# A change to a kernel

A Trainium2 kernel in raw Bass. Each change is traced through the code before it is run; then its result is given, and at the end why.

## The inputs

From the reference program:

~~~python
D_MODEL = 1024
BATCH = 1
SEQ = 1024
DEPTH = 1
N_MIXERS = 2
MLA_HEADS = 16
Q_LORA = 384
KV_LORA = 256
QK_NOPE = 64
QK_ROPE = 32
V_HEAD = 64
ROPE_THETA = 10000.0
Q_BLOCK = 128
MLA_IN = Q_LORA + KV_LORA + QK_ROPE
POOL_WINDOWS = (2, 4, 8, 16)
POOL_GROUPS = len(POOL_WINDOWS)
POOL_GROUP_DIM = D_MODEL // POOL_GROUPS
MOE_GROUPS = 4
EXPERTS_PER_GROUP = 8
N_EXPERTS = MOE_GROUPS * EXPERTS_PER_GROUP
MOE_TOP_K = 2
EXPERT_FF = D_MODEL // 4
DN_ALPHA = (2.0 * DEPTH) ** 0.25
DN_BETA = (8.0 * DEPTH) ** -0.25
LN_EPS = 1e-5
RMS_EPS = 1e-6
N_MLA_LAYERS = (DEPTH + N_MIXERS - 1) // N_MIXERS
N_POOL_LAYERS = DEPTH // N_MIXERS
kernel_name = 'hybrid_mla_pool_hmoe_deepnorm_adaln'
_drawn_inputs = setup_inputs
def setup_inputs(seed: int = 0) -> dict:
    key = jax.random.key(seed)
    ks = jax.random.split(key, 24)
    f32 = jnp.float32
    def nrm(k, shape, scale):
        return jax.random.normal(k, shape, f32) * scale
    offsets = jax.random.randint(ks[2], (BATCH, 1), 0, 1024, dtype=jnp.int32)
    positions = (offsets + jnp.arange(SEQ, dtype=jnp.int32)[None, :]).astype(jnp.int32)
    return {
        'x': nrm(ks[0], (BATCH, SEQ, D_MODEL), 1.0),
        'c': nrm(ks[1], (BATCH, D_MODEL), 1.0),
        'positions': positions,
        'w_mod': nrm(ks[3], (DEPTH, D_MODEL, 6 * D_MODEL), 0.5 * D_MODEL ** -0.5),
        'b_mod': nrm(ks[4], (DEPTH, 6 * D_MODEL), 0.01),
        'ln_g': 1.0 + nrm(ks[5], (DEPTH, 2, D_MODEL), 0.02),
        'ln_b': nrm(ks[6], (DEPTH, 2, D_MODEL), 0.01),
        'w_in': nrm(ks[7], (N_MLA_LAYERS, D_MODEL, MLA_IN), D_MODEL ** -0.5),
        'q_norm_g': 1.0 + nrm(ks[8], (N_MLA_LAYERS, Q_LORA), 0.02),
        'kv_norm_g': 1.0 + nrm(ks[9], (N_MLA_LAYERS, KV_LORA), 0.02),
        'w_uq': nrm(ks[10], (N_MLA_LAYERS, Q_LORA, MLA_HEADS * (QK_NOPE + QK_ROPE)), Q_LORA ** -0.5),
        'w_ukv': nrm(ks[11], (N_MLA_LAYERS, KV_LORA, MLA_HEADS * (QK_NOPE + V_HEAD)), KV_LORA ** -0.5),
        'w_o': nrm(ks[12], (N_MLA_LAYERS, MLA_HEADS * V_HEAD, D_MODEL), DN_BETA * (MLA_HEADS * V_HEAD) ** -0.5),
        'w_pool': nrm(ks[13], (N_POOL_LAYERS, POOL_GROUPS, POOL_GROUP_DIM, POOL_GROUP_DIM), DN_BETA * POOL_GROUP_DIM ** -0.5),
        'pool_scale': 1.0 + nrm(ks[14], (N_POOL_LAYERS, D_MODEL), 0.1),
        'w_group_router': nrm(ks[15], (DEPTH, D_MODEL, MOE_GROUPS), D_MODEL ** -0.5),
        'b_group_router': nrm(ks[16], (DEPTH, MOE_GROUPS), 0.01),
        'w_expert_router': nrm(ks[17], (DEPTH, D_MODEL, N_EXPERTS), D_MODEL ** -0.5),
        'b_expert_router': nrm(ks[18], (DEPTH, N_EXPERTS), 0.01),
        'w_gate': nrm(ks[19], (DEPTH, N_EXPERTS, D_MODEL, EXPERT_FF), D_MODEL ** -0.5),
        'w_up': nrm(ks[20], (DEPTH, N_EXPERTS, D_MODEL, EXPERT_FF), D_MODEL ** -0.5),
        'w_down': nrm(ks[21], (DEPTH, N_EXPERTS, EXPERT_FF, D_MODEL), DN_BETA * EXPERT_FF ** -0.5),
    }
def setup_inputs(seed=0):
    import zlib
    import numpy as np
    out = dict(_drawn_inputs(seed))
    spreads = {}
    factors = {'b_mod': 4.036,
     'ln_b': 3.02,
     'q_norm_g': 8.0,
     'kv_norm_g': 6.839,
     'b_group_router': 7.327,
     'b_expert_router': 5.462}
    for name, (base, spread) in spreads.items():
        noise = np.random.default_rng([zlib.crc32(name.encode()), seed]).standard_normal(out[name].shape)
        drawn = base * np.exp(spread * noise) if base else spread * noise
        out[name] = __import__('jax').numpy.asarray(drawn.astype(out[name].dtype))
    for name, factor in factors.items():
        out[name] = (out[name] * factor).astype(out[name].dtype)
    return out
~~~

## The kernel

This version passes the check below. Parts that the changes do not touch are left out, as marked.

~~~python
from contextlib import ExitStack
import numpy as np
import concourse.bass as bass
from concourse import mybir
F32, F32R, BF16, I32, U32 = mybir.dt.float32, mybir.dt.float32r, mybir.dt.bfloat16, mybir.dt.int32, mybir.dt.uint32
ALU = mybir.AluOpType
ACT = mybir.ActivationFunctionType
AX = mybir.AxisListType
P = 128
D = 1024
S = 1024
T = S // P
KD = D // P
H = 16
QL, KVL, NOPE, ROPE, VH = 384, 256, 64, 32, 64
HR = ROPE // 2
ZW = QL + KVL + ROPE
QH = NOPE + ROPE
KVH = NOPE + VH
G, EPG = 4, 8
E = G * EPG
FF = 256
TOPK = 2
TILES_MAX = E + TOPK * S // P
LOOP_TABLE = TILES_MAX + 4
# ... lines 26 to 35 left out
def build_trunk(nc, x, c, positions, w_mod, b_mod, ln_g, ln_b, w_in, q_norm_g, kv_norm_g, w_uq, w_ukv, w_o,
# ... lines 37 to 41 left out
    with ctx:
        def sb(name, shape, dt=F32):
            return ctx.enter_context(nc.sbuf_tensor(name, shape, dt))
        def sem(name):
            return ctx.enter_context(nc.semaphore(name))
        PS = ctx.enter_context(nc.psum_tensor("banks", [P, 8, 512], F32))
# ... lines 48 to 55 left out
        reg_x = region("reg_x", T * D)
# ... lines 57 to 59 left out
        reg_lat = region("reg_lat", 5 * D)
        reg_work = region("reg_work", 11264)
        reg_klo = region("reg_klo", 2 * S)
        x_tok = reg_x[:].rearrange("p (t d) -> p t d", t=T)
# ... lines 64 to 67 left out
        acc = reg_mod[:]
# ... lines 69 to 73 left out
        at = [0]
# ... lines 75 to 78 left out
        win_sb = work(KD * ZW).rearrange("p (k n) -> p k n", k=KD)
        MOD_BUFS = 4
        mod_w = [reg_up[:, i * 2 * D:(i + 1) * 2 * D] for i in range(MOD_BUFS)]
# ... lines 82 to 84 left out
        k_rot = work(T * ROPE).rearrange("p (t r) -> p t r", t=T)
        rope_k = work(4 * T * HR).rearrange("p (a t r) -> p a t r", a=4, t=T)
        at[0] = 0
        work(4 * S)
        kT_hi = [parts_at(f"kT_hi{i}", "reg_work", i * S, [P, S]) for i in range(2)]
# ... lines 90 to 96 left out
        probs = [work(S) for _ in range(2)]
        pT = [work(S).rearrange("p (b q) -> p b q", b=T) for _ in range(2)]
        at[0] = 0
        work(2 * D)
        oT_hi = [parts_at(f"oT_hi{i}", "reg_work", i * D, [P, KD, P]) for i in range(2)]
        oT_lo = [parts_at(f"oT_lo{i}", "reg_mod", i * D, [P, KD, P]) for i in range(2)]
        wo_hi = parts_at("wo_hi", "reg_up", 0, [P, KD, D])
        wo_lo = parts_at("wo_lo", "reg_x", 0, [P, KD, D])
        h2T = work(D).rearrange("p (k q) -> p k q", k=KD)
# ... lines 106 to 109 left out
        at[0] = 0
# ... lines 111 to 114 left out
        sil = [work(FF) for _ in range(2)]
# ... lines 116 to 127 stand in the diff
        wdn = [reg_mod[:, KD * 2 * FF:KD * 2 * FF + 2 * D].rearrange("p (k n) -> p k n", k=2),
               reg_up[:, KD * 2 * FF:KD * 2 * FF + 2 * D].rearrange("p (k n) -> p k n", k=2)]
        y_at = [reg_x[:, i * D:(i + 1) * D] for i in range(8)] + [reg_up[:, i * D:(i + 1) * D] for i in range(8)]
        ya, yb = y_at[0::2], y_at[1::2]
        ident = sb("ident", [P, P])
# ... lines 133 to 137 left out
        iota_row = sb("iota_row", [P, P])
        iota_tiles = sb("iota_tiles", [P, T])
        row_id = sb("row_id", [P, TOPK * T])
        freq = sb("freq", [P, HR])
        c_col = sb("c_col", [P, KD])
# ... lines 143 to 165 left out
        w_rt = sb("w_rt", [P, KD, G + E])
        b_rt = sb("b_rt", [P, G + E])
        logits = sb("logits", [P, T, G + E])
# ... lines 169 to 184 left out
        wts = sb("wts", [P, TOPK, T])
# ... lines 186 to 188 left out
        tile_end = sb("tile_end", [P, E])
# ... lines 190 to 193 left out
        slot_w = sb("slot_w", [P, LOOP_TABLE])
        past = sb("past", [P, LOOP_TABLE])
        slot_in = sb("slot_in", [P, TOPK, T])
        slot_dv = sb("slot_dv", [P, TOPK, T])
        idx_f = sb("idx_f", [P, LOOP_TABLE])
        idx_u = sb("idx_u", [P, LOOP_TABLE], U32)
# ... lines 200 to 213 stand in the diff
        c_ready = sem("c_ready")
        ld_win = sem("ld_win")
        ld_up = sem("ld_up")
# ... lines 217 to 222 left out
        z_out = sem("z_out")
# ... lines 224 to 228 left out
        znT_out = sem("znT_out")
        ang_done = sem("ang_done")
        trig_done = sem("trig_done")
        krot_done = sem("krot_done")
        krT_done = sem("krT_done")
        krT_out = sem("krT_out")
        krT_lo = sem("krT_lo")
# ... lines 236 to 238 left out
        oT_rest = sem("oT_rest")
# ... lines 240 to 253 left out
        ld_ln2 = sem("ld_ln2")
        ld_xs = [sem(f"ld_xs{i}") for i in range(2)]
        oT_done = sem("oT_done")
        oT_out = sem("oT_out")
        yo_done = sem("yo_done")
        yo_used = sem("yo_used")
# ... lines 260 to 265 left out
        h2T_out = sem("h2T_out")
        lg_done = sem("lg_done")
        lg_out = sem("lg_out")
        rt_exp_in = sem("rt_exp_in")
        rt_exp = sem("rt_exp")
        member_done = sem("member_done")
# ... lines 272 to 278 stand in the diff
        ld_gu = [sem(f"ld_gu{i}") for i in range(2)]
# ... lines 280 to 309 left out
        PROJ = 8
# ... lines 311 to 318 stand in the diff
            sp.dma_start(w_rt[:, :, 0:G], w_gr[0].rearrange("(k p) n -> p k n", p=P)).then_inc(ld_small, 16)
# ... lines 320 to 341 stand in the diff
            sp.dma_start(wuq_sb, w_uq[0].rearrange("(k p) n -> p k n", p=P)).then_inc(ld_up, 16)
            sp.dma_start(wukv_sb, w_ukv[0].rearrange("(k p) n -> p k n", p=P)).then_inc(ld_up, 16)
# ... lines 344 to 346 left out
            sp.dma_start(Ga, ln_g[0, 0:1, :].broadcast_to([P, D])).then_inc(ld_ln, 16)
            sp.dma_start(Ba, ln_b[0, 0:1, :].broadcast_to([P, D])).then_inc(ld_ln, 16)
            for t in range(T):
                if t >= 2:
                    sp.wait_ge(std_in, t - 1)
                sp.dma_start(xs[t % 2], x_t[:, t, :]).then_inc(ld_xs[t % 2], 16)
# ... lines 353 to 357 left out
            sp.wait_ge(tiles_known, 1)
# ... lines 359 to 367 left out
            def refill(i, b, both):
# ... lines 369 to 373 left out
                sp.wait_ge(ye_done, i * 2 + (b + 1))
# ... lines 375 to 384 stand in the diff
            with sp.Fori(0, rounds_less) as i:
                for b in range(2):
# ... lines 387 to 392 stand in the diff
                    sp.dma_start(dst[t], y_rows[a * S + t * P:a * S + (t + 1) * P, :]).then_inc(ld_y[t], 16)
# ... lines 394 to 398 left out
        def _(pe):
            def mm(o, a, b, start, stop):
                return nc.tensor.matmul(o, a, b, start=start, stop=stop, skip_group_check=True)
            pe.wait_ge(consts, 1)
            def xT_group(g):
                half, k = g // KD, g % KD
                pe.wait_ge(ld_x[half], 16)
# ... lines 406 to 413 left out
            pe.wait_ge(mod_done, KD)
# ... lines 415 to 419 left out
            pe.wait_ge(ld_win, 16)
            pe.wait_ge(xT_out, KD)
            def z_tile(t):
                b = 2 * (t % 2)
                if t >= 2:
                    pe.wait_ge(z_out, t - 1)
                for lo, hi in ((0, 512), (512, ZW)):
                    for k in range(KD):
                        ins = mm(PS[:, b + lo // 512, 0:hi - lo], hT[:, k, t * P:(t + 1) * P],
                                 win_sb[:, k, lo:hi], k == 0, k == KD - 1)
                ins.then_inc(z_done, 1)
            def zn_tile(t):
                pe.wait_ge(zn_done, t + 1)
                if t >= 1:
                    pe.wait_ge(znT_out, t)
                for j in range(5):
                    bank, off = (4, j) if j < 3 else (5, j - 3)
                    ins = nc.tensor.transpose(PS[:, bank, off * P:(off + 1) * P], zs[t % 2][:, j * P:(j + 1) * P], ident[:])
                ins.then_inc(znT_done, 1)
            z_tile(0)
# ... lines 440 to 456 stand in the diff
                return mm(o, a_lo, b_hi, False, stop)
# ... lines 458 to 463 stand in the diff
                    pe.wait_ge(proj_out, hn * PROJ + m)
                    if m == 0 or m > 4:
                        pe.wait_ge(lo_out, hn * 4 + max(m - 4, 0))
                half = m % 2
                if m < 2:
                    for t in range(4):
                        for k in range(3):
                            ins = mm(PS[:, bank, t * QH:(t + 1) * QH], qlatT[:, k, (half * 4 + t) * P:(half * 4 + t + 1) * P],
                                     wuq_sb[:, k, bass.ds(hn * QH, QH)], k == 0, k == 2)
                elif m < 4:
                    for t in range(4):
                        for k in range(2):
                            ins = mm(PS[:, bank, t * KVH:(t + 1) * KVH], kvlatT[:, k, (half * 4 + t) * P:(half * 4 + t + 1) * P],
                                     wukv_sb[:, k, bass.ds(hn * KVH, KVH)], k == 0, k == 1)
                elif m < 6:
                    pe.sem_inc(k_turn, 1)
                    for t in range(4):
                        ins = nc.tensor.transpose(PS[0:NOPE, bank, t * P:(t + 1) * P], k_h[:, half * 4 + t, :], ident[:])
                else:
                    if m == 6:
                        pe.wait_ge(q_rot, hn + 1)
                    for t in range(4):
                        ins = nc.tensor.transpose(PS[0:QH, bank, t * P:(t + 1) * P], q_h[:, half * 4 + t, :], ident[:])
                ins.then_inc(proj_done, 1)
# ... lines 488 to 521 left out
            def head(h, hp, first, nxt):
                for i in range(T):
# ... lines 524 to 530 left out
                    elif not first:
                        turn(h - 1, T - 1)
                    if i >= 2:
# ... lines 534 to 542 stand in the diff
                for q in range(2):
# ... lines 544 to 549 left out
            pe.wait_ge(mod_done, MOD_STEPS)
            def mod_row(m):
                sec, half = (2, 4, 3, 5)[m // 2], m % 2
# ... lines 553 to 559 left out
            def turn_o(t):
                for half in range(2):
                    if t >= 1:
                        pe.wait_ge(oT_rest, 2 * t - 1 + half)
                    for k in range(4):
# ... lines 565 to 607 stand in the diff
                for u in range(t + 1):
                    mm(PS[:, 0, t * E:(t + 1) * E], before_bf[:] if u == t else ones_bf[:], member[:, u, :], u == 0, u == t)
# ... lines 610 to 621 stand in the diff
                pe.wait_ge(gathered[b], i * 16 + 16)
                if not (isinstance(i, int) and i == 0 and b == 0):
# ... lines 624 to 662 left out
            turn_hidden(rounds, 1)
# ... lines 664 to 670 stand in the diff
                half, k = g // KD, g % KD
                act.wait_ge(xT_done, g + 1)
                nc.scalar.activation(hT[:, k, half * 512:(half + 1) * 512], PS[:, 4 + g % 4, :], ACT.Identity,
                                     bias=mod_cols[:, k:k + 1], scale=mod_cols[:, KD + k:KD + k + 1]).then_inc(xT_out, 1)
# ... lines 675 to 680 stand in the diff
                act.wait_ge(ms_done, 2 * t + 1)
# ... lines 682 to 686 left out
                for j in range(5):
                    src = PS[:, 4, j * P:(j + 1) * P] if j < 3 else PS[:, 5, (j - 3) * P:(j - 2) * P]
                    dst = qlatT[:, j, t * P:(t + 1) * P] if j < 3 else kvlatT[:, j - 3, t * P:(t + 1) * P]
# ... lines 690 to 702 stand in the diff
                ts = slice(half * 4, half * 4 + 4)
                if m < 2:
                    ins = nc.scalar.activation(q_h[:, ts, :], PS[:, bank, 0:4 * QH].rearrange("p (t d) -> p t d", t=4), ACT.Copy)
                elif m < 4:
                    src = PS[:, bank, :].rearrange("p (t d) -> p t d", t=4)
                    nc.scalar.activation(k_h[:, ts, :], src[:, :, 0:NOPE], ACT.Copy)
                    ins = nc.scalar.activation(v_h[hp][:, ts, :], src[:, :, NOPE:], ACT.Copy)
                elif m < 6:
                    ins = nc.scalar.activation(kT_hi[hp][0:NOPE, half * 512:(half + 1) * 512], PS[0:NOPE, bank, :], ACT.Copy)
                else:
                    ins = nc.scalar.activation(qT_hi[hp][0:QH, half * 512:(half + 1) * 512], PS[0:QH, bank, :], ACT.Copy, scale=SCALE)
                ins.then_inc(proj_out, 1)
# ... lines 715 to 722 left out
            def head(h, hp, nxt):
                for i in range(T):
# ... lines 725 to 727 left out
                    if nxt and i < 4:
                        copy_out(i, h + 1, 1 - hp)
                    if not nxt:
# ... lines 731 to 737 stand in the diff
                for q in range(2):
                    head(hh * 2 + (1 + q), 1 - q, True)
            head(H - 1, 1, False)
            act.wait_ge(o_done, H * T)
            for t in range(T):
                def oT_copy(t):
                    if t >= 2:
                        act.wait_ge(yo_done, t - 1)
                    for half in range(2):
                        act.wait_ge(oT_done, 2 * t + half + 1)
                        nc.scalar.activation(oT_hi[t % 2][:, half * 4:half * 4 + 4, :],
                                             PS[:, half, :].rearrange("p (k q) -> p k q", k=4), ACT.Copy).then_inc(oT_out, 1)
                if t == 0:
                    oT_copy(0)
                if t + 1 < T:
                    oT_copy(t + 1)
                act.wait_ge(std_in, t + 1)
                nc.scalar.activation(std[:, t:t + 1], mv[:, t, 1:2], ACT.Sqrt, bias=eps_ln[:]).then_inc(std_done, 1)
                for half in range(2):
                    act.wait_ge(h2T_done, 2 * t + half + 1)
# ... lines 758 to 764 stand in the diff
            act.wait_ge(table_done, 1)
            rounds = act.value_load(rounds_i[0:1, 0:1], min_val=T - 1, max_val=TILES_MAX // 2 - 1)
            def rows_out(i, b):
                act.wait_ge(xgT_done, i * 2 + (b + 1))
                nc.scalar.activation(xgT[b][:, 0:4, :], PS[:, 0, :].rearrange("p (k q) -> p k q", k=4), ACT.Copy).then_inc(xgT_outA, 1)
# ... lines 770 to 787 left out
        def _(dve):
            links = [0]
            def then(ins):
                links[0] += 1
# ... lines 792 to 803 stand in the diff
                dve.wait_ge(ld_mod[n % MOD_BUFS], 16 * (n // MOD_BUFS + 1))
                if n >= 1:
                    dve.wait_ge(mod_done, n)
                dve_.scalar_tensor_tensor(out=a, in0=mod_w[n % MOD_BUFS], scalar=c_act[:, k:k + 1], in1=a,
                                          op0=ALU.mult, op1=ALU.add).then_inc(mod_done, 1)
            for n in range(KD):
                mod_step(n)
# ... lines 811 to 819 stand in the diff
            then(dve_.tensor_scalar(turns[:], ang[:], float(1.0 / TWO_PI), ROUND, ALU.mult, ALU.add))
# ... lines 821 to 828 left out
            for t in range(T):
# ... lines 830 to 835 left out
                dve_.tensor_copy(zs[t % 2][:, 0:QL + KVL], z_flat[:, 0:QL + KVL]).then_inc(z_out, 1)
# ... lines 837 to 857 left out
            def rest(m, hn, hp):
                dve.wait_ge(proj_out, hn * PROJ + (m + 1))
                half, bank = m % 2, proj_bank(hn, m)
                cols = slice(half * 512, (half + 1) * 512)
# ... lines 862 to 893 left out
            for q in range(2):
                dve_.tensor_tensor(kT_lo[q][NOPE:QH, :], probs[0][NOPE:QH, :], kT_hi[q][NOPE:QH, :].bitcast(F32),
                                   ALU.subtract).then_inc(krT_lo, 1)
# ... lines 897 to 906 left out
            def oT_rests(t):
                for half in range(2):
                    ks = slice(half * 4, half * 4 + 4)
                    dve.wait_ge(oT_out, 2 * t + half + 1)
                    if t >= 2 and half == 0:
                        dve.wait_ge(yo_done, t - 1)
                    dve_.tensor_tensor(oT_lo[t % 2][:, ks, :], PS[:, half, :].rearrange("p (k q) -> p k q", k=4),
                                       oT_hi[t % 2][:, ks, :].bitcast(F32), ALU.subtract).then_inc(oT_rest, 1)
# ... lines 915 to 934 left out
            def normalise(t, r):
# ... lines 936 to 940 left out
# ... lines 941 to 947 stand in the diff
                then(dve_.max_index(g_idx[:, t, :], g_top[:, t, :], gl[:, t, :]))
                then(dve_.tensor_copy(g_idf[:, t:t + 1], g_idx[:, t, 0:1]))
                then(dve_.tensor_scalar(g_hot[:, t, :], iota_row[:, 0:G], g_idf[:, t:t + 1], None, ALU.is_equal))
                then(dve_.tensor_tensor(e_sel, logits[:, t, G:].rearrange("p (g e) -> p g e", g=G),
                                        g_hot[:, t, :].unsqueeze(2).broadcast_to([P, G, EPG]), ALU.mult))
                then(dve_.tensor_reduce(e_in[:, t, :], e_sel.rearrange("p g e -> p e g"), AX.X, ALU.add))
                then(dve_.max(e_top[:, t, :], e_in[:, t, :]))
                dve_.max_index(e_idx[:, t, :], e_top[:, t, :], e_in[:, t, :])
            then(dve_.memset(gl[:], -BIG))
            for t in range(T):
# ... lines 958 to 963 stand in the diff
# ... lines 964 to 966 left out
                dve_.tensor_tensor(r, y, g1p, ALU.mult).then_inc(yo_used, 1)
                dve.wait_ge(yo_used, t + 1)
                then(dve_.scalar_tensor_tensor(out=r, in0=xs[t % 2], scalar=ALPHA, in1=r, op0=ALU.mult, op1=ALU.add))
                normalise(t, r)
                if t >= 2:
                    dve.wait_ge(h2_stored[t % 2], 16 * (t // 2))
# ... lines 973 to 980 stand in the diff
            choose(T - 1)
# ... lines 982 to 1000 left out
            then(dve_.tensor_copy(count[:], PS[:, 1, 0:E]))
            then(dve_.tensor_tensor(over, count[:].unsqueeze(2).broadcast_to([P, E, T]),
# ... lines 1003 to 1017 stand in the diff
            for a in range(TOPK):
                then(dve_.tensor_tensor(picked[:, a], hot[:, a], place, ALU.mult))
            then(dve_.tensor_reduce(slot[:], picked, AX.X, ALU.add))
            then(dve_.tensor_scalar(slot_dv[:], slot[:], 1.0 / P, -0.5 + 0.5 / P, ALU.mult, ALU.add))
            then(dve_.tensor_scalar(slot_dv[:], slot_dv[:], ROUND, None, ALU.add))
# ... lines 1023 to 1042 stand in the diff
            then(dve_.tensor_copy(dst_u[:], row_f[:]))
# ... lines 1044 to 1049 stand in the diff
                dve.wait_ge(xgT_done, i * 2 + (b + 1))
# ... lines 1051 to 1057 left out
            def result_out(i, b):
                dve.wait_ge(ye_done, i * 2 + (b + 1))
                dve.wait_ge(y_free, i * 2 + (b + 1))
                dve_.scalar_tensor_tensor(out=y_e[b], in0=PS[:, 6:8, :].rearrange("p a n -> p (a n)"),
                                          scalar=slot_w[:, bass.ds(i * 2 + b, 1)], in1=g2p, op0=ALU.mult, op1=ALU.mult).then_inc(ye_out, 1)
            dve.sem_inc(ye_out, 1)
# ... lines 1064 to 1077 left out
            dve.wait_ge(ld_ln2, 32)
# ... lines 1079 to 1104 left out
        def _(pool):
            links = [0]
            def then(ins):
                links[0] += 1
                ins.then_inc(pol, 1)
                pool.wait_ge(pol, links[0])
# ... lines 1111 to 1151 left out
            for t in range(T):
                pool.wait_ge(h2_done, t + 1)
                pool.wait_ge(oT_done, 2 * t + 2)
# ... lines 1155 to 1167 left out
            def scatter(i, c, ahead):
# ... lines 1169 to 1174 left out
                if ahead:
                    pool.sem_inc(idx_seen, 1)
                    gather(1 - b)
                pool.wait_ge(ye_out, n + 2)
                pool.sem_inc(idx_seen, 1)
                g_.indirect_dma_start(y_rows, bass.IndirectOffsetOnAxis(dst_now[b][:, 0:1], 0), y_e[b], None,
                                      bounds_check=TOPK * S - 1, oob_is_err=False).then_inc(y_stored[b], 16)
                if c >= 1:
                    pool.wait_ge(y_stored[1 - b], i * 16 + 16)
                    pool.sem_inc(y_free, 1)
            pool.sem_inc(y_free, 2)
            g_.tensor_copy(idx_now[0][:], idx_u[:, 0:1])
            g_.tensor_copy(idx_now[1][:], idx_u[:, 1:2]).then_inc(idx_set, 1)
# ... lines 1188 to 1193 stand in the diff
            scatter(0, 0, True)
# ... lines 1195 to 1201 left out
            pool.sem_inc(y_all, 1)
            def add_bias(t):
                pool.wait_ge(scaled, t + 1)
                g_.tensor_tensor(yb[t], ya[t], lnb2, ALU.add).then_inc(out_done, 1)
            pool.wait_ge(ld_ln2, 32)
# ... lines 1207 to 1210 left out
                    add_bias(u)
# ... lines 1212 to 1218 stand in the diff
    return sum(1 if j < 4 else 2 for j in range(i)) if i >= 0 else -sum(1 if j % T < 4 else 2 for j in range(i, 0))
_INS = ["x", "c", "positions", "w_mod", "b_mod", "ln_g", "ln_b", "w_in", "q_norm_g", "kv_norm_g", "w_uq", "w_ukv", "w_o",
# ... lines 1221 to 1234 left out
~~~

## The check

Each version is built for the chip and then run in the instruction-level simulator with its race detector on. The run must end, and the outputs must be finite and agree with the reference within bounds. A version can fail by a data race, a semaphore race, a deadlock, NaN or inf, wrong values, a read of memory that it has not written, or a refusal by the build. The simulator fills memory that was never written with NaN and refuses most reads of bytes that still belong to an earlier tile.

## Change 1, to the kernel above

~~~diff
--- before.py
+++ after.py
@@ -116,12 +116,12 @@
         y_e = [work(D) for _ in range(2)]
         assert at[0] <= 9 * D
         lng2, lnb2 = reg_lat[:, 0:D], reg_lat[:, D:2 * D]
-        te_cmp = reg_lat[0:1, 2 * D:2 * D + LOOP_TABLE * E].rearrange("p (j e) -> p j e", e=E)
+        te_cmp = reg_lat[:, 2 * D:2 * D + E]
         place = reg_lat[:, 4 * D:4 * D + T * E].rearrange("p (t e) -> p t e", e=E)
         picked = reg_lat[:, 4 * D + T * E:4 * D + 3 * T * E].rearrange("p (a t e) -> p a t e", a=TOPK, e=E)
         hot = reg_x[:, 7 * D:7 * D + TOPK * T * E].rearrange("p (a t e) -> p a t e", a=TOPK, t=T)
         hot_in = reg_x[:, 0:TOPK * T * P].rearrange("p (a t j) -> p a t j", a=TOPK, t=T)
-        hot_dv = reg_x[:, 2 * D:2 * D + TOPK * T * 2 * TILES_MAX].rearrange("p (n a j) -> p n a j", n=TOPK * T, a=2)
+        hot_dv = reg_x[:, 2 * D:2 * D + TOPK * T * 2 * TILES_MAX].rearrange("p (a n j) -> p a n j", n=TOPK * T, a=2)
         over = reg_x[:, 7 * D + TOPK * T * E:7 * D + 3 * T * E].rearrange("p (e t) -> p e t", t=T)
         wgu = [reg_mod[:, 0:KD * 2 * FF].rearrange("p (k n) -> p k n", k=KD),
                reg_up[:, 0:KD * 2 * FF].rearrange("p (k n) -> p k n", k=KD)]
@@ -200,14 +200,15 @@
         dst_u = sb("dst_u", [P, LOOP_TABLE], U32)
         idx_now = [sb(f"idx_now{i}", [P, 1], U32) for i in range(2)]
         dst_now = [sb(f"dst_now{i}", [P, 1], U32) for i in range(2)]
-        te_f = sb("te_f", [1, LOOP_TABLE])
+        te_col = sb("te_col", [P, 1])
         te_i = sb("te_i", [1, LOOP_TABLE], I32)
         rounds_f = sb("rounds_f", [1, 2])
         rounds_i = sb("rounds_i", [1, 2], I32)
         consts = sem("consts")
         ld_x = [sem(f"ld_x{i}") for i in range(2)]
         ld_small = sem("ld_small")
-        ld_bmod = sem("ld_bmod")
+        ld_c = sem("ld_c")
+        ld_bmod = [sem(f"ld_bmod{i}") for i in range(2)]
         acc_zero = sem("acc_zero")
         ld_mod = [sem(f"ld_mod{i}") for i in range(MOD_BUFS)]
         mod_done = sem("mod_done")
@@ -272,7 +273,12 @@
         rank_done = sem("rank_done")
         rank_out = sem("rank_out")
         place_known = sem("place_known")
+        te_in = sem("te_in")
+        te_turned = sem("te_turned")
         hot_done = sem("hot_done")
+        hot_weighed = sem("hot_weighed")
+        w_acc = sem("w_acc")
+        rows_asked = sem("rows_asked")
         idx_acc = sem("idx_acc")
         tiles_known = sem("tiles_known")
         table_done = sem("table_done")
@@ -311,8 +317,27 @@
         POOL_ADDS = 2
         @block.sync
         def _(sp):
-            with nc.allow_non_contiguous_dma(reason="four vectors of at most 1024 elements"):
-                sp.dma_start(c_col[:], c.rearrange("o (k p) -> p (o k)", p=P)).then_inc(ld_small, 16)
+            with nc.allow_non_contiguous_dma(reason="a vector of 1024 elements"):
+                sp.dma_start(c_col[:], c.rearrange("o (k p) -> p (o k)", p=P)).then_inc(ld_c, 16)
+            x_t = x[0].rearrange("(t p) d -> p t d", p=P)
+            wm = w_mod[0].rearrange("(k p) n -> p k n", p=P)
+            def load_mod(n):
+                if n >= MOD_BUFS:
+                    sp.wait_ge(mod_done, n - MOD_BUFS + 1)
+                sec, k = n // KD, n % KD
+                sp.dma_start(mod_w[n % MOD_BUFS], wm[:, k, sec * 2 * D:(sec + 1) * 2 * D]).then_inc(ld_mod[n % MOD_BUFS], 16)
+            for n in range(2):
+                load_mod(n)
+            sp.wait_ge(acc_zero, 1)
+            sp.dma_start(acc[0:1, 0:2 * D], b_mod[:, 0:2 * D]).then_inc(ld_bmod[0], 16)
+            for n in range(2, KD):
+                load_mod(n)
+            sp.dma_start(x_tok[:, 0:4, :], x_t[:, 0:4, :]).then_inc(ld_x[0], 16)
+            sp.dma_start(win_sb, w_in[0].rearrange("(k p) n -> p k n", p=P)).then_inc(ld_win, 16)
+            sp.dma_start(x_tok[:, 4:8, :], x_t[:, 4:8, :]).then_inc(ld_x[1], 16)
+            sp.wait_ge(acc_zero, 2)
+            sp.dma_start(acc[0:1, 2 * D:], b_mod[:, 2 * D:]).then_inc(ld_bmod[1], 16)
+            with nc.allow_non_contiguous_dma(reason="three vectors of at most 1024 elements"):
                 sp.dma_start(qg_col[:], q_norm_g.rearrange("o (k p) -> p (o k)", p=P)).then_inc(ld_small, 16)
                 sp.dma_start(kvg_col[:], kv_norm_g.rearrange("o (k p) -> p (o k)", p=P)).then_inc(ld_small, 16)
                 sp.dma_start(pos_i[:], positions.rearrange("o (t p) -> p (o t)", p=P)).then_inc(ld_small, 16)
@@ -320,22 +345,6 @@
             sp.dma_start(w_rt[:, :, G:], w_er[0].rearrange("(k p) n -> p k n", p=P)).then_inc(ld_small, 16)
             sp.dma_start(b_rt[:, 0:G], b_gr.broadcast_to([P, G])).then_inc(ld_small, 16)
             sp.dma_start(b_rt[:, G:], b_er.broadcast_to([P, E])).then_inc(ld_small, 16)
-            x_t = x[0].rearrange("(t p) d -> p t d", p=P)
-            wm = w_mod[0].rearrange("(k p) n -> p k n", p=P)
-            def load_mod(n):
-                if n >= MOD_BUFS:
-                    sp.wait_ge(mod_done, n - MOD_BUFS + 1)
-                sec, k = n // KD, n % KD
-                sp.dma_start(mod_w[n % MOD_BUFS], wm[:, k, sec * 2 * D:(sec + 1) * 2 * D]).then_inc(ld_mod[n % MOD_BUFS], 16)
-            for n in range(MOD_BUFS):
-                load_mod(n)
-            sp.wait_ge(acc_zero, 1)
-            sp.dma_start(acc[0:1, :], b_mod).then_inc(ld_bmod, 16)
-            for half in range(2):
-                sp.dma_start(x_tok[:, half * 4:half * 4 + 4, :], x_t[:, half * 4:half * 4 + 4, :]).then_inc(ld_x[half], 16)
-            for n in range(MOD_BUFS, KD):
-                load_mod(n)
-            sp.dma_start(win_sb, w_in[0].rearrange("(k p) n -> p k n", p=P)).then_inc(ld_win, 16)
             for n in range(KD, MOD_STEPS):
                 load_mod(n)
             sp.wait_ge(mod_done, MOD_STEPS)
@@ -375,10 +384,10 @@
                 load_down(e_down, b)
             for b in range(2):
                 e_b = expert(b)
+                if b == 1:
+                    sp.wait_ge(rows_asked, 1)
                 load_gate_up(e_b, b)
                 load_down(e_b, b)
-            sp.dma_start(lng2, ln_g[0, 1:2, :].broadcast_to([P, D])).then_inc(ld_ln2, 16)
-            sp.dma_start(lnb2, ln_b[0, 1:2, :].broadcast_to([P, D])).then_inc(ld_ln2, 16)
             e_2 = expert(2)
             sp.wait_ge(hid_done, 1)
             load_gate_up(e_2, 0)
@@ -387,6 +396,8 @@
                     refill(i, b, True)
             refill(rounds_less, 0, True)
             refill(rounds_less, 1, False)
+            sp.dma_start(lng2, ln_g[0, 1:2, :].broadcast_to([P, D])).then_inc(ld_ln2, 16)
+            sp.dma_start(lnb2, ln_b[0, 1:2, :].broadcast_to([P, D])).then_inc(ld_ln2, 16)
             sp.wait_ge(y_all, 1)
             for t in range(T):
                 for a, dst in ((0, ya), (1, yb)):
@@ -440,17 +451,9 @@
             for g in range(KD, 2 * KD):
                 xT_group(g)
             pe.wait_ge(xT_out, 2 * KD)
-            for t in range(T):
-                if t + 1 < T:
-                    z_tile(t + 1)
+            for t in range(T - 1):
+                z_tile(t + 1)
                 zn_tile(t)
-            pe.wait_ge(krot_done, 1)
-            for half in range(2):
-                for t in range(4):
-                    ins = nc.tensor.transpose(PS[0:ROPE, 6 + half, t * P:(t + 1) * P], k_rot[:, half * 4 + t, :], ident[:])
-            ins.then_inc(krT_done, 1)
-            pe.wait_ge(ld_up, 32)
-            pe.wait_ge(znT_out, T)
             def mm_parts(o, a_hi, a_lo, b_hi, b_lo, start, stop):
                 mm(o, a_hi, b_hi, start, False)
                 mm(o, a_hi, b_lo, False, False)
@@ -458,6 +461,10 @@
             def project(m, hn, hp):
                 bank = proj_bank(hn, m)
                 if isinstance(hn, int) and hn == 0:
+                    if m < 2:
+                        pe.wait_ge(znT_out, 4 + 4 * m)
+                    if m == 2:
+                        pe.wait_ge(z_out, T)
                     if m >= 4:
                         pe.wait_ge(proj_out, m - 1 if m < 6 else m - 3)
                 else:
@@ -534,9 +541,17 @@
                         values(h, hp, i - 2)
                     elif not first:
                         values(h - 1, 1 - hp, T - 2 + i)
-            pe.wait_ge(krT_out, 1)
-            pe.wait_ge(krT_lo, 2)
-            for m in range(PROJ):
+            pe.wait_ge(ld_up, 32)
+            project(0, 0, 0)
+            zn_tile(T - 1)
+            for m in range(1, 4):
+                project(m, 0, 0)
+            pe.wait_ge(krot_done, 1)
+            for half in range(2):
+                for t in range(4):
+                    ins = nc.tensor.transpose(PS[0:ROPE, half, t * P:(t + 1) * P], k_rot[:, half * 4 + t, :], ident[:])
+            ins.then_inc(krT_done, 1)
+            for m in range(4, PROJ):
                 project(m, 0, 0)
             head(0, 0, True, True)
             with pe.Fori(0, (H - 2) // 2) as hh:
@@ -565,43 +580,48 @@
                         ins = nc.tensor.transpose(PS[:, half, k * P:(k + 1) * P],
                                                   o_tok[:, t, (half * 4 + k) * P:(half * 4 + k + 1) * P], ident[:])
                     ins.then_inc(oT_done, 1)
-            def out_proj(t):
-                pe.wait_ge(oT_rest, 2 * t + 2)
-                if t >= 2:
-                    pe.wait_ge(yo_used, t - 1)
-                for half in range(2):
-                    cols = slice(half * 512, (half + 1) * 512)
-                    for k in range(KD):
-                        ins = mm_parts(PS[:, 2 + 2 * (t % 2) + half, :], oT_hi[t % 2][:, k, :], oT_lo[t % 2][:, k, :],
-                                       wo_hi[:, k, cols], wo_lo[:, k, cols], k == 0, k == KD - 1)
-                ins.then_inc(yo_done, 1)
-            def route(t):
+            def out_proj(t, half):
+                if half == 0:
+                    pe.wait_ge(oT_rest, 2 * t + 2)
+                    if t >= 2:
+                        pe.wait_ge(yo_used, t - 1)
+                cols = slice(half * 512, (half + 1) * 512)
+                for k in range(KD):
+                    ins = mm_parts(PS[:, 2 + 2 * (t % 2) + half, :], oT_hi[t % 2][:, k, :], oT_lo[t % 2][:, k, :],
+                                   wo_hi[:, k, cols], wo_lo[:, k, cols], k == 0, k == KD - 1)
+                if half == 1:
+                    ins.then_inc(yo_done, 1)
+            def turn_h2(t):
                 pe.wait_ge(h2_done, t + 1)
                 for half in range(2):
-                    if t >= 1 or half == 1:
-                        pe.wait_ge(h2T_out, 2 * t + half)
-                    else:
+                    if t == 0 and half == 0:
                         pe.wait_ge(bc_out, 8)
+                    elif t >= 1:
+                        pe.wait_ge(lg_out if half == 0 else h2T_out, t if half == 0 else 2 * t)
                     for k in range(4):
-                        ins = nc.tensor.transpose(PS[:, 6, k * P:(k + 1) * P],
+                        ins = nc.tensor.transpose(PS[:, 6 + half, k * P:(k + 1) * P],
                                                   h2[t % 2][:, (half * 4 + k) * P:(half * 4 + k + 1) * P], ident[:])
                     ins.then_inc(h2T_done, 1)
+            def route(t):
                 pe.wait_ge(h2T_out, 2 * t + 2)
-                if t >= 1:
-                    pe.wait_ge(lg_out, t)
                 for k in range(KD):
-                    ins = mm(PS[:, 7, 0:G + E], h2T[:, k, :], w_rt[:, k, :], k == 0, k == KD - 1)
+                    ins = mm(PS[:, 6, 0:G + E], h2T[:, k, :], w_rt[:, k, :], k == 0, k == KD - 1)
                 ins.then_inc(lg_done, 1)
             turn_o(0)
             for t in range(T):
                 if t + 1 < T:
                     turn_o(t + 1)
-                out_proj(t)
+                out_proj(t, 0)
+                if t >= 2:
+                    route(t - 2)
+                out_proj(t, 1)
                 if t == 0:
                     for m in range(2, 8):
                         mod_row(m)
                 else:
-                    route(t - 1)
+                    turn_h2(t - 1)
+            route(T - 2)
+            turn_h2(T - 1)
             route(T - 1)
             pe.wait_ge(member_done, 1)
             for t in range(T):
@@ -610,12 +630,17 @@
             for u in range(T):
                 ins = mm(PS[:, 1, 0:E], ones_bf[:], member[:, u, :], u == 0, u == T - 1)
             ins.then_inc(rank_done, 1)
+            pe.wait_ge(te_in, 1)
+            mm(PS[0:1, 5, 0:P], te_col[:], ident[:], True, True).then_inc(te_turned, 1)
             for n in range(TOPK * T):
                 if n % 4 == 0:
                     pe.wait_ge(hot_done, n // 4 + 1)
-                ins = mm(PS[:, 2, 0:2 * TILES_MAX], hot_in[:, n // T, n % T, :], hot_dv[:, n].rearrange("p a j -> p (a j)"),
-                         n == 0, n == TOPK * T - 1)
+                ins = mm(PS[:, 2, 0:TILES_MAX], hot_in[:, n // T, n % T, :], hot_dv[:, 0, n, :], n == 0, n == TOPK * T - 1)
             ins.then_inc(idx_acc, 1)
+            pe.wait_ge(hot_weighed, 1)
+            for n in range(TOPK * T):
+                ins = mm(PS[:, 3, 0:TILES_MAX], hot_in[:, n // T, n % T, :], hot_dv[:, 1, n, :], n == 0, n == TOPK * T - 1)
+            ins.then_inc(w_acc, 1)
             pe.wait_ge(table_done, 1)
             rounds = pe.value_load(rounds_i[0:1, 0:1], min_val=T - 1, max_val=TILES_MAX // 2 - 1)
             def turn_rows(i, b):
@@ -664,7 +689,7 @@
             down(rounds, 1)
         @block.scalar
         def _(act):
-            act.wait_ge(ld_small, 16 * 8)
+            act.wait_ge(ld_c, 16)
             nc.scalar.activation(c_act[:], c_col[:], ACT.Silu).then_inc(c_ready, 1)
             act.wait_ge(cols_out, 1)
             for g in range(16):
@@ -675,6 +700,7 @@
             act.wait_ge(ang_done, 1)
             nc.scalar.activation(sin_t[:], ang[:], ACT.Sin)
             nc.scalar.activation(cos_t[:], turns[:], ACT.Sin).then_inc(trig_done, 1)
+            act.wait_ge(ld_small, 16 * 7)
             for t in range(T):
                 act.wait_ge(z_out, t + 1)
                 nc.scalar.activation(sq_junk, zs[t % 2][:, 0:QL], ACT.Square, scale=QL ** -0.5, accum_out=ms[:, t, 0:1]).then_inc(ms_done, 1)
@@ -690,13 +716,6 @@
                     gw = qg_col[:, j:j + 1] if j < 3 else kvg_col[:, j - 3:j - 2]
                     ins = nc.scalar.activation(dst, src, ACT.Copy, scale=gw)
                 ins.then_inc(znT_out, 1)
-            act.wait_ge(krT_done, 1)
-            for q in (1, 0):
-                for half in range(2):
-                    nc.scalar.activation(kT_hi[q][NOPE:QH, half * 512:(half + 1) * 512], PS[0:ROPE, 6 + half, :], ACT.Copy)
-                    if q == 0:
-                        ins = nc.scalar.activation(probs[0][NOPE:QH, half * 512:(half + 1) * 512], PS[0:ROPE, 6 + half, :], ACT.Copy)
-            ins.then_inc(krT_out, 1)
             def copy_out(m, hn, hp):
                 act.wait_ge(proj_done, hn * PROJ + (m + 1))
                 half, bank = m % 2, proj_bank(hn, m)
@@ -731,7 +750,16 @@
                         if i == 0:
                             act.wait_ge(ld_wo, 16)
                         nc.scalar.activation(wo_hi[:, i, :], wo_sb[:, i, :], ACT.Copy).then_inc(wo_split, 1)
-            for m in range(PROJ):
+            for m in range(4):
+                copy_out(m, 0, 0)
+            act.wait_ge(krT_done, 1)
+            for q in (1, 0):
+                for half in range(2):
+                    nc.scalar.activation(kT_hi[q][NOPE:QH, half * 512:(half + 1) * 512], PS[0:ROPE, half, :], ACT.Copy)
+                    if q == 0:
+                        ins = nc.scalar.activation(probs[0][NOPE:QH, half * 512:(half + 1) * 512], PS[0:ROPE, half, :], ACT.Copy)
+            ins.then_inc(krT_out, 1)
+            for m in range(4, PROJ):
                 copy_out(m, 0, 0)
             head(0, 0, True)
             with act.Fori(0, (H - 2) // 2) as hh:
@@ -758,7 +786,7 @@
                     if half == 0 and t >= 1:
                         act.wait_ge(lg_done, t)
                     nc.scalar.activation(h2T[:, half * 4:half * 4 + 4, :],
-                                         PS[:, 6, :].rearrange("p (k q) -> p k q", k=4), ACT.Copy).then_inc(h2T_out, 1)
+                                         PS[:, 6 + half, :].rearrange("p (k q) -> p k q", k=4), ACT.Copy).then_inc(h2T_out, 1)
             act.wait_ge(rt_exp_in, 1)
             nc.scalar.activation(g_exp[:], g_exp[:], ACT.Exp)
             nc.scalar.activation(e_exp[:], e_dif[:], ACT.Exp).then_inc(rt_exp, 1)
@@ -792,12 +820,13 @@
                 ins.then_inc(vec, 1)
                 dve.wait_ge(vec, links[0])
             dve_ = nc.vector
-            dve_.memset(acc, 0.0).then_inc(acc_zero, 1)
+            dve_.memset(acc[:, 0:2 * D], 0.0).then_inc(acc_zero, 1)
+            dve_.memset(acc[:, 2 * D:], 0.0).then_inc(acc_zero, 1)
             dve_.memset(eps_rms[:], RMS_EPS)
             then(dve_.memset(eps_ln[:], LN_EPS))
             dve.wait_ge(c_ready, 1)
-            dve.wait_ge(ld_bmod, 16)
-            dve.wait_ge(acc_zero, 1)
+            dve.wait_ge(ld_bmod[0], 16)
+            dve.wait_ge(acc_zero, 2)
             def mod_step(n):
                 sec, k = n // KD, n % KD
                 a = acc[:, sec * 2 * D:(sec + 1) * 2 * D]
@@ -811,9 +840,11 @@
             dve.wait_ge(cols_done, 1)
             dve_.tensor_copy(mod_cols[:, 0:KD], PS[:, 0, 0:KD])
             dve_.tensor_scalar(mod_cols[:, KD:], PS[:, 0, KD:2 * KD], 1.0, None, ALU.add).then_inc(cols_out, 1)
+            dve.wait_ge(ld_bmod[1], 16)
             for n in range(KD, KD + 6):
                 mod_step(n)
             dve.wait_ge(consts, 1)
+            dve.wait_ge(ld_small, 16 * 7)
             then(dve_.tensor_copy(pos_f[:], pos_i[:]))
             then(dve_.tensor_tensor(ang[:], pos_f[:].unsqueeze(2).broadcast_to([P, T, HR]),
                                     freq[:].unsqueeze(1).broadcast_to([P, T, HR]), ALU.mult))
@@ -941,7 +972,7 @@
                 then(dve_.tensor_scalar(r, r, mv[:, t, 0:1], rstd[:, t:t + 1], ALU.subtract, ALU.mult))
             def choose(t):
                 dve.wait_ge(lg_done, t + 1)
-                dve_.tensor_tensor(logits[:, t, :], PS[:, 7, 0:G + E], b_rt[:], ALU.add).then_inc(lg_out, 1)
+                dve_.tensor_tensor(logits[:, t, :], PS[:, 6, 0:G + E], b_rt[:], ALU.add).then_inc(lg_out, 1)
                 dve.wait_ge(lg_out, t + 1)
                 then(dve_.tensor_copy(gl[:, t, 0:G], logits[:, t, 0:G]))
                 then(dve_.max(g_top[:, t, :], gl[:, t, :]))
@@ -958,6 +989,8 @@
                 r = r_buf[t % 2]
                 if t + 1 < T:
                     oT_rests(t + 1)
+                if t >= 2:
+                    choose(t - 2)
                 dve.wait_ge(yo_done, t + 1)
                 b = 2 + 2 * (t % 2)
                 y = PS[:, b:b + 2, :].rearrange("p a n -> p (a n)")
@@ -973,8 +1006,7 @@
                     dve.wait_ge(h2T_done, 2 * (t - 1))
                 then(dve_.tensor_tensor(h2[t % 2], r, A2, ALU.mult))
                 dve_.tensor_tensor(h2[t % 2], h2[t % 2], B2, ALU.add).then_inc(h2_done, 1)
-                if t >= 1:
-                    choose(t - 1)
+            choose(T - 2)
             for b in range(2):
                 ins = dve_.memset(xg[b], 0.0)
             then(ins)
@@ -1003,15 +1035,15 @@
                                     iota_tiles[:].unsqueeze(1).broadcast_to([P, E, T]), ALU.is_gt))
             then(dve_.tensor_reduce(n_tiles[:], over, AX.X, ALU.add))
             then(dve_.tensor_tensor_scan(tile_end[:], ones[:, 0:E], n_tiles[:], 0.0, ALU.mult, ALU.add))
-            then(dve_.tensor_tensor(te_cmp, iota_row[0:1, 0:LOOP_TABLE].unsqueeze(2).broadcast_to([1, LOOP_TABLE, E]),
-                                    tile_end[0:1, :].unsqueeze(1).broadcast_to([1, LOOP_TABLE, E]), ALU.is_ge))
-            then(dve_.tensor_reduce(te_f[:], te_cmp, AX.X, ALU.add))
-            then(dve_.tensor_scalar(te_f[:], te_f[:], float(E - 1), None, ALU.min))
-            then(dve_.tensor_copy(te_i[:], te_f[:]))
+            then(dve_.tensor_scalar(te_cmp, tile_end[:], row_id[:, 0:1], None, ALU.is_lt))
+            then(dve_.tensor_reduce(te_col[:], te_cmp, AX.X, ALU.add))
+            dve_.tensor_scalar(te_col[:], te_col[:], float(E - 1), None, ALU.min).then_inc(te_in, 1)
             then(dve_.tensor_scalar(rounds_f[:, 0:1], tile_end[0:1, E - 1:E], 0.5, 0.25, ALU.mult, ALU.add))
             then(dve_.tensor_scalar(rounds_f[:, 0:1], rounds_f[:, 0:1], ROUND, -ROUND - 1.0, ALU.add, ALU.add))
             then(dve_.tensor_scalar(rounds_f[:, 1:2], rounds_f[:, 0:1], -1.0, None, ALU.add))
-            dve_.tensor_copy(rounds_i[:], rounds_f[:]).then_inc(tiles_known, 1)
+            dve_.tensor_copy(rounds_i[:], rounds_f[:])
+            dve.wait_ge(te_turned, 1)
+            dve_.tensor_copy(te_i[:], PS[0:1, 5, 0:LOOP_TABLE]).then_inc(tiles_known, 1)
             then(dve_.tensor_tensor(base[:], tile_end[:], n_tiles[:], ALU.subtract))
             then(dve_.scalar_tensor_tensor(out=place, in0=base[:].unsqueeze(1).broadcast_to([P, T, E]), scalar=float(P),
                                            in1=PS[:, 0, 0:T * E].rearrange("p (t e) -> p t e", t=T), op0=ALU.mult, op1=ALU.add))
@@ -1023,20 +1055,20 @@
             then(dve_.tensor_scalar(slot_dv[:], slot_dv[:], -ROUND, None, ALU.add))
             dve_.scalar_tensor_tensor(out=slot_in[:], in0=slot_dv[:], scalar=-float(P), in1=slot[:], op0=ALU.mult,
                                       op1=ALU.add).then_inc(place_known, 1)
-            then(dve_.tensor_tensor(hot_dv[:, :, 1, :], iota_row[:, 0:TILES_MAX].unsqueeze(1).broadcast_to([P, TOPK * T, TILES_MAX]),
+            then(dve_.tensor_tensor(hot_dv[:, 1], iota_row[:, 0:TILES_MAX].unsqueeze(1).broadcast_to([P, TOPK * T, TILES_MAX]),
                                     slot_dv[:].rearrange("p a t -> p (a t)").unsqueeze(2).broadcast_to([P, TOPK * T, TILES_MAX]),
                                     ALU.is_equal))
-            then(dve_.tensor_tensor(hot_dv[:, :, 0, :], hot_dv[:, :, 1, :],
-                                    row_id[:].unsqueeze(2).broadcast_to([P, TOPK * T, TILES_MAX]), ALU.mult))
-            dve_.tensor_tensor(hot_dv[:, :, 1, :], hot_dv[:, :, 1, :],
-                               wts[:].rearrange("p a t -> p (a t)").unsqueeze(2).broadcast_to([P, TOPK * T, TILES_MAX]), ALU.mult)
+            dve_.tensor_tensor(hot_dv[:, 0], hot_dv[:, 1],
+                               row_id[:].unsqueeze(2).broadcast_to([P, TOPK * T, TILES_MAX]), ALU.mult)
             dve.wait_ge(place_known, 1)
             for n in range(0, TOPK * T, 4):
                 a, ts = n // T, slice(n % T, n % T + 4)
                 dve_.tensor_tensor(hot_in[:, a, ts, :], iota_row[:].unsqueeze(1).broadcast_to([P, 4, P]),
                                    slot_in[:, a, ts].unsqueeze(2).broadcast_to([P, 4, P]), ALU.is_equal).then_inc(hot_done, 1)
+            dve_.tensor_tensor(hot_dv[:, 1], hot_dv[:, 1],
+                               wts[:].rearrange("p a t -> p (a t)").unsqueeze(2).broadcast_to([P, TOPK * T, TILES_MAX]),
+                               ALU.mult).then_inc(hot_weighed, 1)
             dve.wait_ge(idx_acc, 1)
-            dve_.tensor_copy(slot_w[:, 0:TILES_MAX], PS[:, 2, TILES_MAX:2 * TILES_MAX])
             then(dve_.tensor_copy(idx_f[:, 0:TILES_MAX], PS[:, 2, 0:TILES_MAX]))
             then(dve_.tensor_scalar(pad[:], idx_f[:], 0.0, 4.0 * S, ALU.is_equal, ALU.mult))
             then(dve_.scalar_tensor_tensor(out=row_f[:], in0=idx_f[:], scalar=-1.0, in1=pad[:], op0=ALU.add, op1=ALU.add))
@@ -1044,6 +1076,8 @@
             then(dve_.tensor_scalar(past[:], row_f[:], float(S) - 0.5, -float(S), ALU.is_gt, ALU.mult))
             then(dve_.tensor_tensor(row_f[:], row_f[:], past[:], ALU.add))
             dve_.tensor_copy(idx_u[:], row_f[:]).then_inc(table_done, 1)
+            dve.wait_ge(w_acc, 1)
+            then(dve_.tensor_copy(slot_w[:, 0:TILES_MAX], PS[:, 3, 0:TILES_MAX]))
             dve.wait_ge(table_done, 1)
             rounds = dve.value_load(rounds_i[0:1, 0:1], min_val=T - 1, max_val=TILES_MAX // 2 - 1)
             def rows_out(i, b):
@@ -1188,6 +1222,7 @@
             pool.wait_ge(idx_set, 1)
             gather(0)
             gather(1)
+            pool.sem_inc(rows_asked, 1)
             pool.wait_ge(xgT_done, 1)
             then(g_.tensor_copy(idx_now[0][:], idx_u[:, 2:3]))
             gather(0)
@@ -1212,7 +1247,7 @@
             for u in range(T - 2, T):
                 add_bias(u)
 def proj_bank(h, m):
-    return (6, 7, 4, 5)[m % 4] if isinstance(h, int) and h == 0 else 6
+    return (6, 7, 2, 3)[m % 4] if isinstance(h, int) and h == 0 else 6
 def score_start(i):
     return P if i == 4 else 0
 def group_at(i):
~~~

### Trace

1. The hunks in order.
 - Views: `te_cmp` becomes [P, E] in `reg_lat`; `hot_dv` is reordered to (a, n, j).
 - Tensors and semaphores: `te_f` becomes `te_col` [P,1]; `ld_bmod` becomes a pair; `ld_c`, `te_in`, `te_turned`, `hot_weighed`, `w_acc`, `rows_asked` are new.
 - Sync queue: loads are reordered; `b_mod` is split in two; the `ld_ln2` loads move after the refills; `rows_asked` gates the second expert load.
 - PE start: `z_tile`, `zn_tile`, `project` and the k_rot transposes are reordered; `krT` moves to banks 0 and 1; the waits on `krT_out` and `krT_lo` go; `proj_bank` gives 6, 7, 2, 3.
 - PE end: `out_proj` is split by half; `route` becomes `turn_h2` and `route`; h2T uses banks 6 and 7; logits use bank 6.
 - PE tables: `te_col` is turned into bank 5; indices go to bank 2, weights to bank 3.
 - ACT: waits `ld_c` then `ld_small` 112; the krT copies move; h2T reads bank 6+half.
 - DVE: two memsets; `ld_bmod[1]`; `choose` moves; the table code is reordered. Pool: increments `rows_asked`.

2. Start loads. The DVE memsets bring `acc_zero` to 1, then 2; sync waits 1 for columns 0:2D and 2 for the rest. `mod_step(0)` follows `ld_bmod[0]`, and `mod_step(8)` follows `ld_bmod[1]`. `load_mod(7)` waits `mod_done` 4, which of the `load_mod` loads needs only 0 to 3, already issued. Nothing circular here. `ld_small` receives qg, kvg, positions, w_gr, w_er and two biases: 7 x 16 = 112, matching both printed waits.

3. First projections. `project(0)` waits `znT_out` 4 and reads tiles 0 to 3; `project(1)` waits 8 and comes after `zn_tile(7)`. Bank 2 was last written by `z_tile(7)`; m = 2 waits `z_out` 8. For m = 6 the wait is `proj_out` 3, so bank 2 has been copied by ACT; m = 7 waits 4 for bank 3. The krT banks 0 and 1 held `z_tile(6)`, closed by the same `z_out` 8.

4. Does dropping the `krT_out` and `krT_lo` waits expose `kT_hi` and `kT_lo`? ACT makes the krT copies before `copy_out(4)`, and the Trainium skill's PSUM material gives that queue as strict FIFO. The score waits that must cover both lie partly in left-out lines, so this stays unsettled but shows no visible fault. Whether `v_h` overlaps `k_rot` in `reg_work` also rests on left-out lines.

5. `turn_h2` bank safety. For t = 0, `bc_out` 8 frees both banks. For t = 1, half 0 waits `lg_out` 1, so DVE has read the bank-6 logits; half 1 waits `h2T_out` 2. `route(1)` waits `h2T_out` 4 before it overwrites bank 6. As a bank matter this holds. The new wait on `lg_out` needs an order check against the queues, though, because `choose` has moved later.

6. PE by hand.
 - t = 0: `turn_o(0)`, `turn_o(1)`, `out_proj(0)`, six `mod_row` calls.
 - t = 1: `turn_o(2)`, both halves of `out_proj(1)`, `turn_h2(0)`, which needs `h2_done` 1 and `bc_out` 8.
 - t = 2: `turn_o(3)` waits `oT_rest` 5 and 6, given by `oT_rests(2)` in DVE trip 1; then `out_proj(2, 0)`, `route(0)`, `out_proj(2, 1)`, `turn_h2(1)`. This last waits `h2_done` 2, then `lg_out` 1, before its first transpose can lift `h2T_done` from 2 to 3.

7. ACT by hand.
 - Trip 0: `oT_copy(0)`, `oT_copy(1)`, square root, h2T copies after `h2T_done` 1 and 2.
 - Trip 1: `oT_copy(2)` brings `oT_out` to 6; the square root follows `std_in` 2; then `act.wait_ge(h2T_done, 2 * t + half + 1)` with t = 1, half = 0 wants 3.
 - Trip 2 would begin with `oT_copy(3)`, giving `oT_out` 7 and 8. It is behind the wait for `h2T_done` 3 in ACT's program order.

8. DVE by hand.
 - Trip 0: `oT_rests(1)`, no `choose`; it ends with `h2_done` 1.
 - Trip 1: `oT_rests(2)` waits `oT_out` 5 and 6, no `choose` since `if t >= 2:` fails; it ends with `h2_done` 2.
 - Trip 2: `oT_rests(t + 1)` is `oT_rests(3)`, whose first wait is `dve.wait_ge(oT_out, 2 * t + half + 1)` with t = 3: 7. Only afterwards comes `choose(0)`, whose first add makes `lg_out` 1.

9. Is the loop closed? PE in `turn_h2(1)` wants `lg_out` 1. DVE gives that in `choose(0)`, but first wants `oT_out` 7. ACT gives that in `oT_copy(3)`, but first wants `h2T_done` 3. PE gives that in `turn_h2(1)`. Every wait is unconditional. Could another increment open it? `oT_out` rises only in `oT_copy`, two per tile: 6 after tiles 0, 1 and 2. In the printed lines `lg_out` rises only in `choose`, whose own check `dve.wait_ge(lg_out, t + 1)` matches one per tile. `h2T_done` rises only in `turn_h2`, two per tile. No alternative exists.

10. Cross-check against the old order, to be sure the trace does not also condemn the passing version. There `choose(0)` stood at the end of DVE trip 1, ahead of `oT_rests(3)`, and the transposes in `route(1)` waited only `h2T_out` 2 and 3. ACT trip 1 therefore got its `h2T_done` 3 without any need of DVE trip 2. The old chain moves on; the cycle comes from the late `choose` together with the new `lg_out` wait.

11. Later changes, briefly. `te_col` is written and clamped before `te_in`; the matmul by `ident` lands in bank 5 on one partition, and DVE waits `te_turned` before reading. `hot_dv[:, 1]` is rescaled after `hot_in`; its second use waits `hot_weighed`, and the index plane 0 is separate from it. `slot_w` is copied after `w_acc`. `rows_asked` comes after `gather(1)`, which needs `table_done` work and no second expert. None of these is reached if step 9 stands.

12. Weighing. Step 4 leaves a possible exposure in unseen lines; step 9 is a three-engine cycle with fixed numbers, the same on every schedule, met at the third tile of the output projection. No race or wrong value found precedes it. The forecast is a stall in which PE waits for `lg_out` 1, DVE for `oT_out` 7 and ACT for `h2T_done` 3.

Verdict before the run: it deadlocks (chance of passing: 3 in 100).

### Result

The version deadlocked.

~~~text
DeadlockException: Deadlock detected!
simulate(): machine quiescent with 37 timeline(s) still parked — deadlock:
  core 0 I-144: parked on SemWait { wait: SyncWait { sync_type: semaphore, id: 163, ant_name: Some("h2_done"), wait_mode: sem_ge_imm, wait_value: Some(3), wait_reg: None }, receive_overhead_ns: 0 }
  core 0 I-2086: parked on SemWait { wait: SyncWait { sync_type: semaphore, id: 169, ant_name: Some("lg_out"), wait_mode: sem_ge_imm, wait_value: Some(1), wait_reg: None }, receive_overhead_ns: 29 }
~~~

## Trying a fix

Step 9 holds: the parked wait for `lg_out` 1 is its `turn_h2(1)` wait, and the cut list's `h2_done` 3 is work DVE's third trip never reaches. With the orders on ACT and PE as they stand, `choose(t - 2)` must precede `oT_rests(t + 1)`; it needs only `route(t - 2)`, and the shared bank 6 keeps its guard.

~~~diff
--- before.py
+++ after.py
@@ -988,8 +988,8 @@
             for t in range(T):
                 r = r_buf[t % 2]
+                if t >= 2:
+                    choose(t - 2)
                 if t + 1 < T:
                     oT_rests(t + 1)
-                if t >= 2:
-                    choose(t - 2)
                 dve.wait_ge(yo_done, t + 1)
                 b = 2 + 2 * (t % 2)
~~~

In trip 2 `choose(0)` waits `lg_done` 1 from `route(0)`, which needs only `oT_rest` 6, `yo_used` 1 and `h2T_out` 2, all already given. Then `turn_h2(1)` frees ACT for `oT_copy(3)`, and `oT_rests(3)` follows. The same counts close every later trip, and `choose(6)` stays ahead of `turn_h2(7)`. The remaining risk is a fault in the table code or in aliases on left-out lines, which the stall would have hidden. Chance of passing: 84 in 100.

The patched version passed the check.

The run confirms that the cycle is gone, and that nothing behind it fails in the simulator; the patched version was not run on a chip. The patch cures the fault and keeps the `turn_h2`/`route` split and the bank move. It gives up no order that could have run: `oT_copy(t + 1)` stands on ACT behind the `h2T_done` counts of `turn_h2(t - 1)`, and PE reaches that only after `route(t - 2)`. By hand count, `choose(t - 1)` back at the trip's end would also free the loop, undoing that move.

## Why change 1 failed

The rule comes from the code: on in-order program streams, a wait whose only increment lies behind another blocked wait, round a closed loop, never ends. A chip would hang too (not run); the Trainium skill's debugging page names an unsatisfiable set of waits as a hang.

Before the change `choose(t - 1)` ended DVE's trip, ahead of the next `oT_rests`, and the transposes had no `lg_out` wait.

The trace in hindsight. The forecast was right, and steps 6 to 9 decided it. Of its three waits the printed messages show only `lg_out` 1; the waits for `oT_out` 7 and `h2T_done` 3 follow from the code, and the patched run bears the cycle out.

Step 10 is false in "waited only `h2T_out` 2 and 3": the old `route(1)` also waited `h2_done` 2, through `pe.wait_ge(h2_done, t + 1)`. DVE trip 1 gives that, so the conclusion stands. Step 6 is loose in "its first transpose": `h2T_done` rises on the fourth transpose of that half, behind the same wait.

Step 4 rested on left-out lines. The patched version leaves those lines as they were and passes, so the simulator shows no fault there. The table and `slot_w` order in step 11 is likewise settled only in the simulator.

To carry over. When a wait is added on one engine, or its producer is moved later on another, follow every engine's program order through a middle trip, listing what each must pass before the increment, the third engine's copies included.
